# A change to a kernel

A Trainium2 kernel in raw Bass. Each change is traced through the code before it is run; then its result is given, and at the end why.

## The inputs

From the reference program:

~~~python
D_MODEL = 1024
BATCH = 1
SEQ = 128
DEPTH = 2
DEC_BATCH = 1
DEC_SEQ = 512
PAST_LEN = 256
GRID_W = 64
N_HEADS = 8
KV_HEADS = 2
HEAD_DIM = 64
Q_GROUP = N_HEADS // KV_HEADS
WINDOW = 128
BLOCK = 128
ROPE_THETA = 10000.0
R_HEADS = 8
R_HEAD = 64
RW = R_HEADS * R_HEAD
LORA_W = 64
LORA_A = 64
LORA_G = 128
ATT_Q = N_HEADS * HEAD_DIM
ATT_KV = KV_HEADS * HEAD_DIM
D_IN = ATT_Q + 2 * ATT_KV + 3 * RW
MIX_W = ATT_Q + RW
D_FF = 2816
N_EXPERTS = 8
TOP_K = 2
D_FF_EXPERT = 1408
N_DENSE = (DEPTH + 1) // 2
N_MOE = DEPTH // 2
NORM_EPS = 1e-6
GN_EPS = 64e-5
NEG_INF = -1e30
kernel_name = 'hybrid_dit_rwkv7_swa_prefix_step'
_drawn_inputs = setup_inputs
def setup_inputs(seed: int = 0) -> dict:
    key = jax.random.key(seed)
    ks = iter(jax.random.split(key, 48))
    def nrm(shape, scale):
        return jax.random.normal(next(ks), shape, jnp.float32) * scale
    D = D_MODEL
    return {
        'x_prompt': nrm((BATCH, SEQ, D), 1.0),
        'x_sample': nrm((DEC_BATCH, DEC_SEQ, D), 1.0),
        'cache_k': nrm((DEC_BATCH, DEPTH, PAST_LEN, KV_HEADS, HEAD_DIM), 1.0),
        'cache_v': nrm((DEC_BATCH, DEPTH, PAST_LEN, KV_HEADS, HEAD_DIM), 1.0),
        'state_rwkv': nrm((DEC_BATCH, DEPTH, 2, R_HEADS, R_HEAD, R_HEAD), 0.5),
        'c': nrm((DEC_BATCH, D), 1.0),
        'c_ctx': nrm((D,), 1.0),
        'w_mod': nrm((DEPTH, D, 6 * D), 0.5 * D ** -0.5),
        'b_mod': nrm((DEPTH, 6 * D), 0.02),
        'g_pre_mix': 1.0 + nrm((DEPTH, D), 0.1),
        'g_post_mix': 1.0 + nrm((DEPTH, D), 0.1),
        'g_pre_ffn': 1.0 + nrm((DEPTH, D), 0.1),
        'g_post_ffn': 1.0 + nrm((DEPTH, D), 0.1),
        'w_in': nrm((DEPTH, D, D_IN), D ** -0.5),
        'mu_shift': 0.5 + nrm((DEPTH, 3 * RW), 0.1),
        'w_o': nrm((DEPTH, MIX_W, D), MIX_W ** -0.5),
        'attn_sink': nrm((DEPTH, N_HEADS), 0.5),
        'rw_w0': -0.5 + nrm((DEPTH, 2, RW), 0.5),
        'rw_w1': nrm((DEPTH, 2, D, LORA_W), D ** -0.5),
        'rw_w2': nrm((DEPTH, 2, LORA_W, RW), 0.1 * LORA_W ** -0.5),
        'rw_a0': nrm((DEPTH, 2, RW), 0.5),
        'rw_a1': nrm((DEPTH, 2, D, LORA_A), D ** -0.5),
        'rw_a2': nrm((DEPTH, 2, LORA_A, RW), 0.5 * LORA_A ** -0.5),
        'rw_g1': nrm((DEPTH, D, LORA_G), D ** -0.5),
        'rw_g2': nrm((DEPTH, LORA_G, RW), LORA_G ** -0.5),
        'rw_k_k': 0.85 + nrm((DEPTH, RW), 0.05),
        'rw_k_a': 1.0 + nrm((DEPTH, RW), 0.05),
        'rw_r_k': nrm((DEPTH, R_HEADS, R_HEAD), 0.1),
        'rw_ln_g': 1.0 + nrm((DEPTH, RW), 0.1),
        'rw_ln_b': nrm((DEPTH, RW), 0.02),
        'ffn_w1': nrm((N_DENSE, D, D_FF), D ** -0.5),
        'ffn_w3': nrm((N_DENSE, D, D_FF), D ** -0.5),
        'ffn_w2': nrm((N_DENSE, D_FF, D), D_FF ** -0.5),
        'moe_router': nrm((N_MOE, D, N_EXPERTS), D ** -0.5),
        'moe_w1': nrm((N_MOE, N_EXPERTS, D, D_FF_EXPERT), D ** -0.5),
        'moe_w3': nrm((N_MOE, N_EXPERTS, D, D_FF_EXPERT), D ** -0.5),
        'moe_w2': nrm((N_MOE, N_EXPERTS, D_FF_EXPERT, D), D_FF_EXPERT ** -0.5),
    }
def setup_inputs(seed=0):
    import zlib
    import numpy as np
    out = dict(_drawn_inputs(seed))
    spreads = {}
    factors = {'attn_sink': 28.2, 'rw_w1': 2.679, 'rw_w2': 3.21, 'rw_ln_b': 3.372}
    for name, (base, spread) in spreads.items():
        noise = np.random.default_rng([zlib.crc32(name.encode()), seed]).standard_normal(out[name].shape)
        drawn = base * np.exp(spread * noise) if base else spread * noise
        out[name] = __import__('jax').numpy.asarray(drawn.astype(out[name].dtype))
    for name, factor in factors.items():
        out[name] = (out[name] * factor).astype(out[name].dtype)
    return out
~~~

## The kernel

This version passes the check below. Parts that the changes do not touch are left out, as marked.

~~~python
from contextlib import ExitStack
import numpy as np
import concourse.bass as bass
from concourse import mybir
ALU = mybir.AluOpType
ACT = mybir.ActivationFunctionType
AX = mybir.AxisListType
F32 = mybir.dt.float32
F32R = mybir.dt.float32r
I32 = mybir.dt.int32
BF16 = mybir.dt.bfloat16
P = 128
D = 1024
KC = D // P
# ... lines 15 to 17 left out
NT = T // P
DEPTH = 2
PAST = 256
NH, KVH, HD = 8, 2, 64
# ... lines 22 to 31 left out
NE = 8
DFE = 1408
FT = DFF // P
FE = DFE // P
CAP = 256
RANK_CAP = [256, 240, 208, 192, 176, 160, 144, 128]
RANK_AT = [0, 1, 2, 3, 4, 5, 6, 7]
CAPS = [RANK_CAP[r] for r in RANK_AT]
# ... lines 40 to 48 left out
WO_B = 8
DENSE_B = 3 * FT
EXP_B = 3 * FE
# ... lines 52 to 56 left out
WO_AT = [4 * MOD_MID + PROJ_B, PROJ_AT[1] + PROJ_B + 4 * (2 * MOD_G - MOD_MID)]
FFN_AT = [WO_AT[0] + WO_B, WO_AT[1] + WO_B]
N_BLOCKS = FFN_AT[1] + NE * EXP_B
MOE_FIRST = N_BLOCKS - NE * EXP_B
# ... lines 61 to 78 left out
def constants():
# ... lines 80 to 86 left out
    for ch in range(P):
# ... lines 88 to 103 left out
    ch = i % HD
# ... lines 105 to 138 left out
        self.name, self.sem, self.count, self.last = name, sem, {}, None
    def sig(self, what):
        self.count[what] = self.count.get(what, 0) + 1
        self.last = (self.sem[what], self.count[what])
        return self.sem[what], 1
# ... lines 144 to 149 left out
def build(nc, blocks, x_all, small, cond, sinkrows, router, low2, cache_k, cache_v, state, consts,
          y_all, new_k, new_v, new_state, h_rows, y_rows, h_plain):
    ctx = ExitStack()
    with ctx:
# ... lines 154 to 180 left out
        ps = ctx.enter_context(nc.psum_tensor("ps", [P, 8, 512], F32))
        sem = {n: ctx.enter_context(nc.semaphore(n)) for n in SEMS}
# ... lines 183 to 300 left out
        w_ffn = take_r("w_ffn", 3 * D, b=3, d=D)
# ... lines 302 to 322 left out
        key, rank, pos, cap_e, eid, over_e, y_base = (take(NE) for _ in range(7))
# ... lines 324 to 330 left out
        htok = take(NT * D, i=NT, d=D)
        cursor[0] = 0
        htok_lo = take_r("htok_lo", NT * D, i=NT, d=D)
# ... lines 334 to 337 left out
        hg0 = take_r("hg0", 2 * KC * CAP, h=2, c=KC, s=CAP)
# ... lines 339 to 341 left out
        ge_hi = take_r("ge_hi", 2 * CAP, f=2, s=CAP)
        ge_lo = take_r("ge_lo", 2 * CAP, f=2, s=CAP)
        SEL_AT = cursor[0]
        sel = take_r("sel", NT * CAP, i=NT, s=CAP)
        selT = take_r("selT", 2 * T, s=2, t=T)
        sel_f = take(NT * CAP, i=NT, s=CAP)
# ... lines 348 to 351 left out
        htok_hi = take_r("htok_hi", NT * D, i=NT, d=D)
        cursor[0] = MIX_END
        hg1 = take_r("hg1", 2 * KC * CAP, h=2, c=KC, s=CAP)
        cursor[0] = ATT_AT
        htok_lo0 = take_r("htok_lo0", NT * D, i=NT, d=D)
        cursor[0] = FFN_END
        sel0 = take_r("sel0", NT * CAP, i=NT, s=CAP)
# ... lines 359 to 368 left out
        def hg(k):
            return hg1 if k < NE and k % 2 else hg0
        def slots(k):
            return CAPS[k] if k < NE else CAP
        def tiles(k):
            return [(s, min(P, slots(k) - P * s)) for s in range((slots(k) + P - 1) // P)]
# ... lines 375 to 382 left out
            return 4 + (2 * f + w) % 3
        def up_at(f, w):
# ... lines 385 to 390 stand in the diff
            return ps[:, bank, 0:2 * n].rearrange("p (h n) -> p n h", h=2)
        u_sum, v_sum = ftmp[:, 0, CAP:2 * CAP], ftmp[:, 1, CAP:2 * CAP]
# ... lines 393 to 398 left out
        flag_i = sb("flag_i", [1, 16], I32)
# ... lines 400 to 413 left out
        def mm_split(nc, dst, w_hi, w_lo, m_hi, m_lo, start, stop):
            nc.tensor.matmul(dst, w_hi, m_hi, start=start, stop=False)
            nc.tensor.matmul(dst, w_hi, m_lo, start=False, stop=False)
            return nc.tensor.matmul(dst, w_lo, m_hi, start=False, stop=stop)
        def mm640_split(nc, n, w_hi, w_lo, h_hi, h_lo, start, stop):
            for h in range(2):
                sl = slice(320 * h, 320 * h + 320)
                mm = mm_split(nc, pair_r(n)[:, sl], w_hi, w_lo, h_hi[:, sl], h_lo[:, sl], start, stop)
# ... lines 422 to 425 left out
        def MOE_SP(sp):
            def body():
                sp.wait_ge(sem["post_tmp"], post_before(3) + NT)
                sp.dma_start(htok[:, :, :], h_plain.rearrange("(i p) d -> p i d", p=P)).then_inc(sem["h_back"], 16)
                for m in range(2 * NE * EXP_B):
                    n = N_BLOCKS + m
                    sp.wait_ge(sem["block_used"], n - RING + 1)
                    sp.dma_start(ring[:, n % RING, :], blocks[MOE_FIRST + m % (NE * EXP_B)]).then_inc(ring_sem[n % RING], 16)
            with_flag(sp, flag_of(sp), body)
        def flag_of(eng):
            eng.wait_ge(sem["rt_rank"], 3)
            return eng.value_load(flag_i[0:1, 0:1], min_val=0, max_val=T + CAP)
        def with_flag(eng, r, body):
            with eng.If(r > CAP):
# ... lines 440 to 535 left out
        def decay_slots(u):
            return slice(0, 2) if u % 2 == 0 else slice(1, 3)
# ... lines 538 to 561 left out
        X_FFN = [2 * KC, 5 * KC]
# ... lines 563 to 572 left out
        def ffn_high(n):
            m, last = n - FFN_AT[0], n - FFN_AT[0] - DENSE_B + 3
# ... lines 575 to 578 left out
            return w_ffn[:, n % 3, :]
        def ff_blocks(g):
            return FFN_AT[0] + 3 * FF_GROUPS[g][0]
# ... lines 582 to 587 left out
        def norm_cols(g):
            return (slice(CTX, T), slice(512, 1024)) if g else (slice(0, CTX), slice(384, 512))
# ... lines 590 to 593 left out
        def _(sp):
            sp.dma_start(con[:, :], consts).then_inc(sem["consts_in"], 16)
            sp.dma_start(par[:, :], small).then_inc(sem["cond_in"], 16)
            sp.dma_start(condT[:, :, :], cond).then_inc(sem["cond_in"], 16)
            sp.dma_start(sink[:, :], sinkrows).then_inc(sem["cond_in"], 16)
            sp.dma_start(rout[:, :, :], router).then_inc(sem["cond_in"], 16)
            expert = []
# ... lines 601 to 607 stand in the diff
                    sp.dma_start(ring[:, n % RING, :], blocks[n]).then_inc(ring_sem[n % RING], 16)
                else:
                    p, c = divmod(n - MOE_FIRST, EXP_B)
                    sp.dma_start(ring[:, n % RING, :], blocks[bass.ds(expert[p] * EXP_B + (MOE_FIRST + c), 1)].rearrange("n p d -> p (n d)")).then_inc(ring_sem[n % RING], 16)
                if n == 3:
                    sp.dma_start(x[:, :, :], x_all.rearrange("(i p) d -> p i d", p=P)).then_inc(sem["x_in"], 16)
            MOE_SP(sp)
        @block.tensor
        def _(pe):
# ... lines 617 to 639 left out
            def mod_block(q, bank):
                b = blk()
                for j in range(2):
                    kc = 2 * q + j
                    t = kc % 4
                    mm = nc.tensor.matmul(ps[32 * t:32 * t + 32, bank, :], cond32[:, kc, :], b[:, j * 512:(j + 1) * 512], start=kc < 4, stop=kc >= 4)
                mm.then_inc(sem["block_used"], 1)
                used[0] += 1
            def mod_turn(m, bank):
                pe.wait_ge(sem["mod_row"], m + 1)
                for j in range(4):
                    mm = nc.tensor.matmul(ps[:, bank, 2 * j:2 * j + 2], modrow[:, j * P:(j + 1) * P], C("turn"), start=True, stop=True)
# ... lines 652 to 674 left out
            def norm_into(k, first, w_h, hi):
                for kc in range(KC + 2):
# ... lines 677 to 679 left out
                    if j >= 0:
                        if j == 0:
                            w_l = first_split()
                        pe.wait_ge(sem["x_lo"], first + j + 1)
# ... lines 684 to 1101 left out
            def wo_first(l, i, fc):
                if i == 0:
                    pe.wait_ge(sem["x_lo"], X_FFN[l] - WO_B + fc + 1)
# ... lines 1105 to 1217 left out
            def ff_last(g, f0, f1):
                first, n = used[0], (f1 - f0) // 2
                held = [(ffn_high(first + d), ring_lo[:, (first + d) % RING, :]) for d in range(2 * n)]
                for i in range(NT):
                    tok = slice(i * P, (i + 1) * P)
                    def part(h, f):
                        w_h, w_l = held[n * h + (f - f0) // 2]
                        half = slice(f % 2 * 512, (f % 2 + 1) * 512)
# ... lines 1226 to 1245 left out
            def route_phase():
# ... lines 1247 to 1259 left out
                nc.tensor.matmul(ps[:, 1, 0:NT * NE], C("before"), msk.rearrange("p i e -> p (i e)"), start=True, stop=False, skip_group_check=True)
                for j in range(NT):
                    n = NT - j
                    mm = nc.tensor.matmul(ps[:, 1, (j + 1) * NE:(NT + 1) * NE].rearrange("p (n e) -> p n e", e=NE), C("ones"),
                                          msk[:, j, :].unsqueeze(1).broadcast_to([P, n, NE]), start=False, stop=j == NT - 1, skip_group_check=True)
                mm.then_inc(sem["rt_cum"], 1)
                tokens(4)
            def logits(first):
                pe.wait_ge(sem["rt_w"], 1)
                for kc in range(first, first + 4):
                    pe.wait_ge(sem["norm_ev_act"], KC * 3 + kc + 1)
                    pe.wait_ge(sem["norm_ev_dve"], KC * 3 + kc + 1)
                    r = slice(32 * (kc - first), 32 * (kc - first) + 32)
# ... lines 1273 to 1276 left out
            def tokens(i):
                if i >= 3:
                    pe.wait_ge(sem["htok_ev"], i - 2)
# ... lines 1280 to 1298 stand in the diff
                    pe.wait_ge(sem["selt_ev"], turns_before(n) + 1)
                for i in range(NT):
                    mm = nc.tensor.transpose(pair640(3 if n else 1)[:, i * P:(i + 1) * P], sel_f[:, i, s * P:(s + 1) * P], ident)
                mm.then_inc(sem["selt_tr"], 1)
            def up(k, f):
                m, n = hg(k), slots(k)
                for w in range(2):
                    if 2 * f + w >= 3:
                        pe.wait_ge(sem["up_ev"], up_before(k, f, w) - 2)
# ... lines 1308 to 1313 stand in the diff
                    done(mm)
            def down(k, g):
                pe.wait_ge(sem["eh_lo"], hidden_before(k) + g + 1)
                w_h, w_l = split_blk(w_ffn)
                for s, rows in tiles(k):
                    r = slice(s * P, s * P + rows)
                    for h in range(2):
                        half = slice(h * 512, (h + 1) * 512)
# ... lines 1322 to 1324 left out
            def combine(n):
                for i in range(NT):
# ... lines 1327 to 1329 left out
                    for h in range(2):
# ... lines 1331 to 1335 left out
                        for s in range(2 if n else LAST_TILES):
                            half = slice(h * 512, (h + 1) * 512)
                            w = selT[:, s, i * P:(i + 1) * P]
                            nc.tensor.matmul(ps[:, 6 + m % 2, :], w, ye_hi[:, s, half], start=s == 0, stop=False)
                            mm = nc.tensor.matmul(ps[:, 6 + m % 2, :], w, ye_lo[:, s, half], start=False, stop=s == (1 if n else LAST_TILES - 1))
# ... lines 1341 to 1348 stand in the diff
                    if f >= 1:
                        if f == 1 and e >= 1:
# ... lines 1351 to 1353 left out
                    if kc is not None:
                        if kc == 0:
                            pe.wait_ge(sem["hg_in"], 16 * (e + 1))
                        else:
                            pe.wait_ge(sem["gat_lo"], KC * (e + 1) + kc)
                        for s, _ in tiles(e + 1):
                            mm = nc.tensor.transpose(ps[:, 7, s * P:(s + 1) * P], gt[:, s, kc * P:(kc + 1) * P], ident)
                        mm.then_inc(sem["gat_mm"], 1)
                    if e == NE - 1 and 8 <= f < 8 + LAST_TILES:
                        pe.wait_ge(sem["sel_dve"], 2)
# ... lines 1364 to 1367 left out
            def moe_pass(k, n):
                gather(k, n)
# ... lines 1370 to 1373 left out
                pe.wait_ge(sem["gat_lo"], KC * (k + 1))
# ... lines 1375 to 1405 left out
        def _(act):
# ... lines 1407 to 1416 left out
            def w_hi(high, n):
                slots = high.shape[1]
                act.wait_ge(ring_sem[n % RING], 16 * (n // RING + 1))
                act.wait_ge(sem["block_used"], n - slots + 1)
                A(high[:, n % slots, :], ring[:, n % RING, :], ACT.Copy).then_inc(*E.sig("w_hi"))
            def mod_row(m, bank):
# ... lines 1423 to 1425 left out
                A(modrow[:, :], ps[:, bank, :], ACT.Copy).then_inc(*E.sig("mod_row"))
# ... lines 1427 to 1659 left out
            def wo_weight(l, fc):
                n = WO_AT[l] + fc
                act.wait_ge(ring_sem[n % RING], 16 * (n // RING + 1))
                A(w_wo[:, fc, :], ring[:, n % RING, :], ACT.Copy).then_inc(*E.sig("w_hi"))
# ... lines 1664 to 1705 left out
            def wo_phase(l):
# ... lines 1707 to 1730 left out
                if l == 0:
# ... lines 1732 to 1734 left out
                    w_first_hi(FFN_AT[0] + 1)
# ... lines 1736 to 1739 left out
            def w_first_hi(n):
                act.wait_ge(ring_sem[n % RING], 16 * (n // RING + 1))
                act.wait_ge(sem["block_used"], n - 1)
                A(ffn_high(n), ring[:, n % RING, :], ACT.Copy).then_inc(*E.sig("w_hi"))
# ... lines 1744 to 1753 left out
            def dense_phase(l):
                first = FFN_AT[l]
# ... lines 1756 to 1773 left out
                for i in range(NT):
                    for h in range(2):
                        half = slice(h * 512, (h + 1) * 512)
# ... lines 1777 to 1785 left out
            def ff_w_hi(n):
                act.wait_ge(ring_sem[n % RING], 16 * (n // RING + 1))
                act.wait_ge(sem["block_used"], min(n - 2, FFN_AT[0] + DENSE_B - 6))
                A(ffn_high(n), ring[:, n % RING, :], ACT.Copy).then_inc(*E.sig("w_hi"))
            def route_phase():
                act.wait_ge(sem["rt_lg"], 1)
                A(logit_rows, pair640(0), ACT.Copy).then_inc(*E.sig("rt_row"))
                for i in range(NT):
                    act.wait_ge(sem["htok_tr"], i + 1)
# ... lines 1795 to 1801 stand in the diff
                    A(gate[:, j, :], lg[:, j, :], ACT.Exp, bias=rstat[:, j:j + 1]).then_inc(*E.sig("rt_exp"))
# ... lines 1803 to 1811 stand in the diff
            def hidden(k, f, more):
                first, n = FFN_AT[1] + k * EXP_B, slots(k)
                w_hi(w_ffn, first + up_at(f, 0) + 3)
# ... lines 1815 to 1818 left out
                if more or f < FE - 1:
                    w_hi(w_ffn, first + up_at(f, 1) + 3)
                act.wait_ge(sem["eh_g"], hidden_before(k) + f + 1)
                A(ge_hi[:, f % 2, 0:n], v_sum[:, 0:n], ACT.Copy).then_inc(*E.sig("eh_hi"))
                if f >= 1 and (more or f < FE - 1):
                    w_hi(w_ffn, first + up_at(f, 1) + 4)
# ... lines 1825 to 1836 stand in the diff
                        fin_diags(4 * (f - 2), 4 * (f - 1))
                first = FFN_AT[1] + e * EXP_B
                act.wait_ge(sem["block_used"], first + EXP_B)
                if e < NE - 1:
# ... lines 1841 to 1845 left out
                    w_hi(w_ffn, first + EXP_B + 2)
# ... lines 1847 to 1849 left out
                for n in range(2 * n_tiles):
                    A(ye_hi[:, n // 2, (n % 2) * 512:(n % 2 + 1) * 512], ps[:, n, :], ACT.Copy).then_inc(*E.sig("ey_ev"))
# ... lines 1852 to 1858 stand in the diff
                    hidden(k, f, k not in LAST_PASS)
                act.wait_ge(sem["block_used"], first + EXP_B)
                out_hi(2)
                if k not in LAST_PASS:
                    w_hi(w_ffn, first + EXP_B + 2)
            for l in range(DEPTH):
# ... lines 1865 to 1878 left out
                else:
# ... lines 1880 to 1885 left out
                    def body():
                        next_phase()
                        act.wait_ge(sem["h_back"], 16)
                        for n in range(3):
                            w_hi(w_ffn, N_BLOCKS + n)
# ... lines 1891 to 1897 left out
        def _(dve):
# ... lines 1899 to 1910 left out
            def w_lo(high, n):
                split[0] += 1
                dve.wait_ge(sem["w_hi"], split[0])
                dve.wait_ge(ring_sem[n % RING], 16 * (n // RING + 1))
                V.tensor_tensor(ring_lo[:, n % RING, :], ring[:, n % RING, :], high[:, n % high.shape[1], :], ALU.subtract).then_inc(*E.sig("w_lo"))
            def x_lo(low, x_f, high):
                x_split[0] += 1
                dve.wait_ge(sem["x_hi"], x_split[0])
                V.tensor_tensor(low, x_f, high, ALU.subtract).then_inc(*E.sig("x_lo"))
            def mod_bias(m, bank):
# ... lines 1921 to 1938 left out
                    V.scalar_tensor_tensor(tiny[:, 16:32], tiny[:, 0:16], 1.0, cf, ALU.add, ALU.mult).then_inc(*E.sig("dve_step"))
# ... lines 1940 to 1988 left out
                        V.tensor_tensor(sh[:, 0:CTX], pr[:, 0:128], pr[:, 2:130], ALU.add).then_inc(*E.sig("dve_step"))
                        V.tensor_tensor(sh[:, CTX:T], pr[:, 129:641], pr[:, 131:643], ALU.add).then_inc(*E.sig("dve_step"))
# ... lines 1991 to 2005 left out
                V.tensor_tensor(stat(t, 4), stat(t, 2), stat(t, 3), ALU.add).then_inc(*E.sig("dve_step"))
# ... lines 2007 to 2021 left out
            def att_phase(l):
                sinks = sink[:, l * NH:(l + 1) * NH].rearrange("p (g c) -> p c g", g=2)
                for t in range(N_ATT + 4):
                    if 2 <= t < N_ATT + 2:
                        divide(l, t - 2)
                    if t < N_ATT:
                        dve.wait_ge(sem["at_s"], l * N_ATT + t + 1)
                        V.tensor_reduce(by_tile(stat(t, 4)) if t < N_CTXU else stat(t, 4), scores_of(t), AX.X, ALU.max).then_inc(*E.sig("dve_step"))
                        dve.wait_ge(*E.own_last())
                        V.tensor_tensor(by_tile(stat(t, 1)), by_tile(stat(t, 4)), sinks[:, query_tiles(t), :], ALU.max).then_inc(*E.sig("dve_step"))
                        dve.wait_ge(*E.own_last())
                        V.tensor_scalar(stat(t, 0), stat(t, 1), -1.0, None, ALU.mult).then_inc(*E.sig("dve_step"))
                        V.tensor_tensor(by_tile(stat(t, 1)), sinks[:, query_tiles(t), :], by_tile(stat(t, 1)), ALU.subtract).then_inc(*E.sig("at_max"))
# ... lines 2035 to 2050 left out
                V.tensor_scalar(t.bitcast(I32), v.bitcast(I32), 1, None, ALU.logical_shift_right).then_inc(*E.sig("dve_step"))
                dve.wait_ge(*E.own_last())
                V.tensor_scalar(r.bitcast(I32), t.bitcast(I32), -1.0, float(0x5F3759DF), ALU.mult, ALU.add).then_inc(*E.sig("dve_step"))
                for k in range(4):
                    dve.wait_ge(*E.own_last())
                    V.scalar_tensor_tensor(t, r, -0.5, r, ALU.mult, ALU.mult).then_inc(*E.sig("dve_step"))
                    dve.wait_ge(*E.own_last())
                    V.tensor_tensor(t, t, v, ALU.mult).then_inc(*E.sig("dve_step"))
# ... lines 2059 to 2079 left out
                V.tensor_tensor(by_head(at_dst[:, t, :, :]), src[:, :, :, w, :], spread5(C(up), len(tiles)), ALU.mult).then_inc(*E.sig("dve_step"))
# ... lines 2081 to 2176 left out
                    V.scalar_tensor_tensor(b_dec[:, :], kdt[:, :], 1.0, kk, ALU.add, ALU.mult).then_inc(*E.sig("dve_step"))
# ... lines 2178 to 2202 left out
            def wo_weight(l, fc):
                n = WO_AT[l] + fc
                split[0] += 1
                dve.wait_ge(sem["w_hi"], split[0])
                dve.wait_ge(ring_sem[n % RING], 16 * (n // RING + 1))
                V.tensor_tensor(ring_lo[:, n % RING, :], ring[:, n % RING, :], w_wo[:, fc, :], ALU.subtract).then_inc(*E.sig("w_lo"))
            def gn_center(l, c, src):
                y = oT[:, 4 + c, :]
                dve.wait_ge(sem["gn_mean_mm"], l * NPAIR + c + 1)
                V.tensor_tensor(y, y, pair640(src), ALU.subtract).then_inc(*E.sig("gn_cent"))
# ... lines 2213 to 2268 left out
                V.tensor_scalar(pstat[:, i:i + 1], pstat[:, i:i + 1], 1.0 / D, NORM_EPS, ALU.mult, ALU.add).then_inc(*E.sig("dve_step"))
# ... lines 2270 to 2281 left out
                V.tensor_scalar(nstat[:, i:i + 1], nstat[:, i:i + 1], 1.0 / D, NORM_EPS, ALU.mult, ALU.add).then_inc(*E.sig("dve_step"))
# ... lines 2283 to 2288 left out
            def wo_phase(l):
# ... lines 2290 to 2297 left out
                if l == 0:
                    for n in (FFN_AT[0], FFN_AT[0] + 1):
                        split[0] += 1
                        dve.wait_ge(sem["w_hi"], split[0])
                        dve.wait_ge(ring_sem[n % RING], 16 * (n // RING + 1))
                        V.tensor_tensor(ring_lo[:, n % RING, :], ring[:, n % RING, :], ffn_high(n), ALU.subtract).then_inc(*E.sig("w_lo"))
# ... lines 2304 to 2307 left out
            def dense_phase(l):
                first = FFN_AT[l]
                ff_w_lo(first + 2)
                for g, (f0, f1) in enumerate(FF_GROUPS):
                    last = g == len(FF_GROUPS) - 1
                    for f in range(f0, f1):
                        n = ff_blocks(g) + 2 * (f - f0)
                        dve.wait_ge(sem["eh_th"], f + 1)
                        V.scalar_tensor_tensor(ftmp[:, f % 2, :], ftmp[:, f % 2, :], 1.0, pair_r(ff_pair(g, f, 0)), ALU.add, ALU.mult).then_inc(*E.sig("dve_step"))
# ... lines 2317 to 2320 left out
                        V.tensor_tensor(g_lo[:, f - f0, :], g_f[:, f - f0, :], g_hi[:, f - f0, :], ALU.subtract).then_inc(*E.sig("eh_lo"))
# ... lines 2322 to 2336 left out
                for i in range(NT):
                    vec = ff_vec[:, min(i, 1), :]
                    for h in range(2):
                        half = slice(h * 512, (h + 1) * 512)
# ... lines 2341 to 2350 left out
            def ff_w_lo(n):
                split[0] += 1
                dve.wait_ge(sem["w_hi"], split[0])
                dve.wait_ge(ring_sem[n % RING], 16 * (n // RING + 1))
                V.tensor_tensor(ring_lo[:, n % RING, :], ring[:, n % RING, :], ffn_high(n), ALU.subtract).then_inc(*E.sig("w_lo"))
            def sum_half(g, h, used):
                dve.wait_ge(sem["block_used"], used)
                half = slice(h * 512, (h + 1) * 512)
# ... lines 2359 to 2364 left out
            def route_phase():
                dve.wait_ge(sem["rt_mm"], 1)
                V.tensor_copy(lg, ps[:, 0, 0:40].rearrange("p (i e) -> p i e", i=NT)).then_inc(*E.sig("dve_step"))
# ... lines 2368 to 2371 left out
                V.tensor_scalar(rstat[:, 0:5], m8[:, :, 0], -1.0, None, ALU.mult).then_inc(*E.sig("dve_step"))
                V.tensor_tensor(msk, lg, m8[:, :, 1:2].broadcast_to([P, NT, NE]), ALU.is_ge).then_inc(*E.sig("rt_max"))
                for i in range(2):
                    x_lo(htok_lo0[:, i, :], htok[:, i, :], htok_hi[:, i, :])
                dve.wait_ge(sem["rt_cum"], 1)
                V.scalar_tensor_tensor(rk, ps[:, 1, 0:40].rearrange("p (i e) -> p i e", i=NT), 1.0, msk, ALU.add, ALU.mult).then_inc(*E.sig("dve_step"))
                V.scalar_tensor_tensor(key, ps[:, 1, 40:48], float(NE), C("iota")[:, 0:NE], ALU.mult, ALU.subtract).then_inc(*E.sig("dve_step"))
                dve.wait_ge(*E.own_last())
                V.tensor_tensor(above, key.unsqueeze(1).broadcast_to([P, NE, NE]), key.unsqueeze(2).broadcast_to([P, NE, NE]), ALU.is_gt).then_inc(*E.sig("dve_step"))
                V.tensor_scalar(rk, rk, -1.0, None, ALU.add).then_inc(*E.sig("rt_rank"))
                dve.wait_ge(*E.own_last_of("dve_step"))
                V.tensor_reduce(rank, above, AX.X, ALU.add).then_inc(*E.sig("dve_step"))
# ... lines 2384 to 2391 left out
                V.tensor_reduce(eid, ptmp[:, 0].rearrange("p e q -> p q e"), AX.X, ALU.add).then_inc(*E.sig("dve_step"))
                V.tensor_reduce(rstat[:, 20:25], mtmp, AX.X, ALU.add).then_inc(*E.sig("dve_step"))
# ... lines 2394 to 2402 stand in the diff
                V.tensor_reduce(y_base, ptmp[:, 1], AX.X, ALU.add).then_inc(*E.sig("dve_step"))
                V.tensor_reduce(rstat[:, 16:17], over_e, AX.X, ALU.max).then_inc(*E.sig("dve_step"))
# ... lines 2405 to 2412 stand in the diff
                V.scalar_tensor_tensor(dst, ranks, 1.0, place[:, :, p].unsqueeze(1).broadcast_to([P, NT, NE]), ALU.add, ALU.mult).then_inc(*E.sig("dve_step"))
            def gates():
                dve.wait_ge(sem["rt_exp"], NT)
                V.tensor_tensor(gate, gate, msk, ALU.mult).then_inc(*E.sig("dve_step"))
                dve.wait_ge(*E.own_last())
                V.tensor_reduce(rstat[:, 5:10], gate, AX.X, ALU.add).then_inc(*E.sig("dve_step"))
# ... lines 2419 to 2426 left out
                V.scalar_tensor_tensor(posn, pos.unsqueeze(1).broadcast_to(wide), float(ROWS), rk, ALU.mult, ALU.add).then_inc(*E.sig("dve_step"))
                dve.wait_ge(*E.own_last())
                V.scalar_tensor_tensor(posn, posn, 1.0, msk, ALU.add, ALU.mult).then_inc(*E.sig("dve_step"))
                dve.wait_ge(*E.own_last())
                V.tensor_reduce(pick[:, 1, :], posn, AX.X, ALU.max).then_inc(*E.sig("dve_step"))
                V.tensor_scalar(posm, posn, -1.0, float(2 * NE * ROWS), ALU.mult, ALU.add).then_inc(*E.sig("dve_step"))
                dve.wait_ge(*E.own_last())
                V.tensor_tensor(posm, posm, msk, ALU.mult).then_inc(*E.sig("dve_step"))
                dve.wait_ge(*E.own_last())
                V.tensor_reduce(pick[:, 0, :], posm, AX.X, ALU.max).then_inc(*E.sig("dve_step"))
                dve.wait_ge(*E.own_last())
                V.tensor_scalar(pick[:, 0, :], pick[:, 0, :], -1.0, float(2 * NE * ROWS), ALU.mult, ALU.add).then_inc(*E.sig("dve_step"))
                dve.wait_ge(*E.own_last())
                V.tensor_scalar(send_i, pick, -1.0, None, ALU.add).then_inc(*E.sig("ix_ev"))
            def weights():
# ... lines 2442 to 2444 left out
                V.tensor_tensor(posm, gate, place[:, :, NE - 1].unsqueeze(1).broadcast_to(wide), ALU.mult).then_inc(*E.sig("dve_step"))
                V.tensor_tensor(main, rk, cap_e.unsqueeze(1).broadcast_to(wide), ALU.is_lt).then_inc(*E.sig("dve_step"))
                dve.wait_ge(*E.own_last())
                V.tensor_reduce(last_rk, mtmp, AX.X, ALU.add).then_inc(*E.sig("dve_step"))
                V.tensor_reduce(last_gate, posm, AX.X, ALU.add).then_inc(*E.sig("dve_step"))
                V.tensor_tensor(main, main, msk, ALU.mult).then_inc(*E.sig("dve_step"))
                V.tensor_tensor(yrow, rk, y_base.unsqueeze(1).broadcast_to(wide), ALU.add).then_inc(*E.sig("dve_step"))
                dve.wait_ge(*E.own_last())
                V.scalar_tensor_tensor(main, pos.unsqueeze(1).broadcast_to(wide), float(NE - 1), main, ALU.is_lt, ALU.mult).then_inc(*E.sig("dve_step"))
                dve.wait_ge(*E.own_last())
                for w in range(2):
                    V.tensor_tensor(posm, posn, pick[:, w, :].unsqueeze(2).broadcast_to(wide), ALU.is_equal).then_inc(*E.sig("dve_step"))
                    dve.wait_ge(*E.own_last())
                    V.tensor_tensor(posm, posm, main, ALU.mult).then_inc(*E.sig("dve_step"))
                    dve.wait_ge(*E.own_last())
                    V.tensor_tensor(mtmp, posm, gate, ALU.mult).then_inc(*E.sig("dve_step"))
                    V.tensor_tensor(posm, posm, yrow, ALU.mult).then_inc(*E.sig("dve_step"))
                    dve.wait_ge(*E.own_last())
                    V.tensor_reduce(wgt[:, w, :], mtmp, AX.X, ALU.add).then_inc(*E.sig("dve_step"))
# ... lines 2464 to 2467 left out
            def moe_start(low):
                for i in range(NT):
                    x_lo(low[:, i, :], htok[:, i, :], htok_hi[:, i, :])
            def select(k, n, e, base):
                dve.wait_ge(sem["gat_mm"], KC * k)
# ... lines 2473 to 2475 left out
                for i in range(NT):
                    V.tensor_scalar(sel[:, i, :], C("iota"), rstat[:, 20 + i:21 + i], None, ALU.is_equal).then_inc(*E.sig("dve_step"))
                for i in range(NT):
                    ins = V.tensor_scalar(sel_f[:, i, :], C("iota"), rstat[:, 20 + i:21 + i], None, ALU.is_equal)
                    ins.then_inc(*E.sig("sel_dve" if i == NT - 1 else "dve_step"))
            def select_last():
                dve.wait_ge(sem["gat_mm"], NE * KC)
# ... lines 2483 to 2492 stand in the diff
                dve.wait_ge(sem["block_used"], first + up_at(f, 0) + 1)
                V.tensor_reduce(u, summed(up_bank(f, 0), n), AX.X, ALU.add).then_inc(*E.sig("up_ev"))
                w_lo(w_ffn, first + up_at(f, 0) + 3)
# ... lines 2496 to 2503 left out
                if more or f < FE - 1:
                    w_lo(w_ffn, first + up_at(f, 1) + 3)
                dve.wait_ge(sem["eh_hi"], hidden_before(k) + f + 1)
                dve.wait_ge(sem["eh_g"], hidden_before(k) + f + 1)
                V.tensor_tensor(ge_lo[:, f % 2, 0:n], v, ge_hi[:, f % 2, 0:n], ALU.subtract).then_inc(*E.sig("eh_lo"))
                if f >= 1 and (more or f < FE - 1):
                    w_lo(w_ffn, first + up_at(f, 1) + 4)
            def out_lo(n):
                for m in range(4 if n else 2 * LAST_TILES):
                    dve.wait_ge(sem["ey_ev"], out_before(n) + m + 1)
                    half = slice((m % 2) * 512, (m % 2 + 1) * 512)
                    V.tensor_tensor(ye_lo[:, m // 2, half], ps[:, m, :], ye_hi[:, m // 2, half], ALU.subtract).then_inc(*E.sig("ey_lo"))
# ... lines 2516 to 2528 left out
                V.scalar_tensor_tensor(fo[:, i, :], yback[:, i % 2, 1, :], wgt[:, 1, i:i + 1], fo[:, i, :], ALU.mult, ALU.add).then_inc(*E.sig("back_ev"))
            def moe_expert(e):
# ... lines 2531 to 2537 stand in the diff
                for f in range(FE):
# ... lines 2539 to 2545 stand in the diff
                        select_last()
                    if e == NE - 1 and 4 <= f < 4 + NT:
                        take_back(f - 4)
                if e < NE - 1:
                    w_lo(w_ffn, first + EXP_B + 2)
# ... lines 2551 to 2553 left out
            def moe_pass(k, n):
# ... lines 2555 to 2561 stand in the diff
                        select(k + 1, n + 1, (k + 1) % NE, CAP * ((k + 1) // NE - 1))
                out_lo(n)
                combine(n, e)
                if k not in LAST_PASS:
                    w_lo(w_ffn, first + EXP_B + 2)
            for l in range(DEPTH):
# ... lines 2568 to 2577 left out
                else:
# ... lines 2579 to 2583 left out
                    def body():
                        next_phase()
                        for n in range(3):
                            w_lo(w_ffn, N_BLOCKS + n)
                        V.tensor_tensor(rk, rk, cap_e.unsqueeze(1).broadcast_to([P, NT, NE]), ALU.subtract).then_inc(*E.sig("dve_step"))
                        dve.wait_ge(*E.own_last())
                        select(NE, 1, 0, 0)
                        moe_start(htok_lo)
# ... lines 2592 to 2599 left out
        def _(pool):
# ... lines 2601 to 2622 left out
            def moe_rows():
                pool.wait_ge(sem["ix_ev"], 1)
                for i in range(NT):
                    pool.wait_ge(sem["htok_ev"], i + 1)
# ... lines 2627 to 2629 left out
                pool.dma_start(h_plain.rearrange("(i p) d -> p i d", p=P), htok[:, :, :]).then_inc(sem["h_out"], 16)
                pool.wait_ge(sem["sent"], 16 * 2 * NT)
                def fetch(e):
                    pool.wait_ge(sem["gat_mm"], KC * e)
# ... lines 2634 to 2729 left out
def kernel(**a):
# ... lines 2731 to 2793 left out
    for name, v in ins.items():
        v = np.ascontiguousarray(v)
        arrays["in_" + name] = v
        args.append(nc.dram_tensor("in_" + name, v.shape, mybir.dt.from_np(v.dtype), kind="ExternalInput").ap())
    for name, shape in (("y_all", (T, D)), ("new_k", (DEPTH, CTX, KVH * HD)), ("new_v", (DEPTH, CTX, KVH * HD)),
                        ("new_state", (DEPTH, 2, NPAIR, P, HD))):
        args.append(nc.dram_tensor("out_" + name, shape, F32, kind="ExternalOutput").ap())
    for name, rows in (("h_rows", NE * ROWS), ("y_rows", Y_AT[NE - 1]), ("h_plain", T)):
        args.append(nc.dram_tensor(name, (rows, D), F32, kind="Internal").ap())
# ... lines 2803 to 2808 left out
~~~

## The check

Each version is built for the chip and then run in the instruction-level simulator with its race detector on. The run must end, and the outputs must be finite and agree with the reference within bounds. A version can fail by a data race, a semaphore race, a deadlock, NaN or inf, wrong values, a read of memory that it has not written, or a refusal by the build. The simulator fills memory that was never written with NaN and refuses most reads of bytes that still belong to an earlier tile. The race detector takes semaphore waits and drains, with what follows from them, as order. Queue order serves between TensorE's matmuls and transposes, except in the row-tile case below; on another engine it does not order a compute instruction's write after an earlier compute instruction's read, whatever the distance. It also counts as data races, when nothing orders them, two engines on one PSUM bank and 32-partition quadrant, reads included; two matmuls from different row tiles of one tiling mode into one bank and quadrant; and two Pool instructions in which different Q7 cores both read or both write the same 16 partitions, the cores being counted from each operand's start partition. A wait on an engine's compute instruction covers its earlier compute instructions. Most reads of SBUF or PSUM bytes last written under another tensor's name are refused, padding included.

## Change 1, to the kernel above

~~~diff
--- before.py
+++ after.py
@@ -385,6 +385,14 @@
             return 2 * f + w + max(0, f - 1)
         def up_before(k, f, w):
             return 2 * FE * k + 2 * f + w
+        def gathered(k, kc):
+            n = slots(k)
+            if k == 0:
+                return ps[:, kc % 4, (kc // 4) * CAP:(kc // 4) * CAP + n]
+            return ps[:, 7 if k < NE else 4 + kc % 2, 0:n]
+        FIRST_ORDER = (0, 4, 1, 5, 2, 6, 3, 7)
+        def gathered_no(k, kc):
+            return KC * k + (2 * (kc % 4) + 2 if k == 0 else kc + 1)
         def halves(bank, n):
             return ps[:, bank, 0:2 * n].rearrange("p (h n) -> p h n", h=2)
         def summed(bank, n):
@@ -601,7 +609,9 @@
             for n in range(N_BLOCKS):
                 if n == MOE_FIRST:
                     sp.wait_ge(sem["rt_rank"], 2)
-                    expert = [sp.value_load(flag_i[0:1, 1 + p:2 + p], min_val=0, max_val=NE - 1) for p in range(NE)]
+                if n >= MOE_FIRST and (n - MOE_FIRST) % EXP_B == 0:
+                    p = (n - MOE_FIRST) // EXP_B
+                    expert.append(sp.value_load(flag_i[0:1, 1 + p:2 + p], min_val=0, max_val=NE - 1))
                 if n >= RING:
                     sp.wait_ge(sem["block_used"], n - RING + 1)
                 if n < MOE_FIRST:
@@ -1280,19 +1290,28 @@
                 for kc in range(KC):
                     mm = nc.tensor.transpose(pair(1 + i % 3)[:, kc * P:(kc + 1) * P], hT_route[:, kc, i * P:(i + 1) * P], ident)
                 mm.then_inc(sem["htok_tr"], 1)
+            def gather_first():
+                pe.wait_ge(sem["sel_dve"], 1)
+                pe.wait_ge(sem["htok_ev"], 4)
+                for i in range(NT):
+                    pe.wait_ge(sem["x_lo"], X_FFN[1] + i + 1)
+                    for kc in FIRST_ORDER:
+                        ch, dst = slice(kc * P, (kc + 1) * P), gathered(0, kc)
+                        nc.tensor.matmul(dst, htok_hi[:, i, ch], sel0[:, i, 0:CAPS[0]], start=i == 0 and kc < 4, stop=False, skip_group_check=True)
+                        mm = nc.tensor.matmul(dst, htok_lo0[:, i, ch], sel0[:, i, 0:CAPS[0]], start=False, stop=i == NT - 1, skip_group_check=True)
+                        if i == NT - 1:
+                            mm.then_inc(sem["gat_mm"], 1)
             def gather(k, n):
-                pe.wait_ge(sem["sel_dve"], n + 2 if n else 1)
-                if n <= 1:
-                    pe.wait_ge(sem["x_lo"], X_FFN[1] + (n + 1) * NT)
-                lo, pick_rows = (htok_lo0, sel0) if n == 0 else (htok_lo, sel)
+                pe.wait_ge(sem["sel_dve"], n + 2)
+                if n == 1:
+                    pe.wait_ge(sem["x_lo"], X_FFN[1] + 2 * NT)
                 for kc in range(KC):
-                    b = 4 + kc % 2
                     if kc >= 2:
                         pe.wait_ge(sem["gat_lo"], KC * k + kc - 1)
                     for i in range(NT):
                         ch = slice(kc * P, (kc + 1) * P)
-                        nc.tensor.matmul(ps[:, b, 0:CAP], htok_hi[:, i, ch], pick_rows[:, i, :], start=i == 0, stop=False)
-                        mm = nc.tensor.matmul(ps[:, b, 0:CAP], lo[:, i, ch], pick_rows[:, i, :], start=False, stop=i == NT - 1)
+                        nc.tensor.matmul(gathered(k, kc), htok_hi[:, i, ch], sel[:, i, :], start=i == 0, stop=False)
+                        mm = nc.tensor.matmul(gathered(k, kc), htok_lo[:, i, ch], sel[:, i, :], start=False, stop=i == NT - 1)
                     mm.then_inc(sem["gat_mm"], 1)
             def turn_sel(n, s):
                 if s == 1:
@@ -1308,6 +1327,8 @@
                     w_h, w_l = split_blk(w_ffn)
                     both = halves(up_bank(f, w), n)
                     for kc in range(KC):
+                        if k == 0 and f == 0 and w == 0:
+                            pe.wait_ge(sem["gat_lo"], kc + 1)
                         c = slice(kc * P, (kc + 1) * P)
                         nc.tensor.matmul(both, w_h[:, c], m[:, :, kc, 0:n], start=kc == 0, stop=False)
                         mm = nc.tensor.matmul(both[:, 0, :], w_l[:, c], m[:, 0, kc, 0:n], start=False, stop=kc == KC - 1)
@@ -1341,8 +1362,9 @@
                         mm.then_inc(sem["comb_mm"], 1)
             def moe_expert(e):
                 if e == 0:
-                    gather(0, 0)
-                pe.wait_ge(sem["gat_lo"], KC * (e + 1))
+                    gather_first()
+                else:
+                    pe.wait_ge(sem["gat_lo"], KC * (e + 1))
                 for f in range(FE + 1):
                     if f < FE:
                         up(e, f)
@@ -1795,7 +1817,7 @@
                     A(htok[:, i, :], pair(1 + i % 3), ACT.Copy).then_inc(*E.sig("htok_ev"))
                     act.wait_ge(sem["htok_ev"], i + 1)
                     A(htok_hi[:, i, :], htok[:, i, :], ACT.Copy).then_inc(*E.sig("x_hi"))
-                for n in range(3):
+                for n in range(2):
                     w_hi(w_ffn, FFN_AT[1] + n)
                 act.wait_ge(sem["rt_max"], 1)
                 for j in range(NT):
@@ -1803,9 +1825,11 @@
             def moe_start():
                 for i in range(NT):
                     A(htok_hi[:, i, :], htok[:, i, :], ACT.Copy).then_inc(*E.sig("x_hi"))
-            def gather_ev(k, kc, bank):
-                act.wait_ge(sem["gat_mm"], KC * k + kc + 1)
-                A(hg(k)[:, 0, kc, 0:slots(k)], ps[:, bank, 0:slots(k)], ACT.Copy).then_inc(*E.sig("gat_ev"))
+            def gather_ev(k, kc):
+                act.wait_ge(sem["gat_mm"], gathered_no(k, kc))
+                if k == 0 and kc >= 4:
+                    act.wait_ge(sem["gat_lo"], kc - 3)
+                A(hg(k)[:, 0, kc, 0:slots(k)], gathered(k, kc), ACT.Copy).then_inc(*E.sig("gat_ev"))
             def turn_ev(n, s):
                 act.wait_ge(sem["selt_tr"], turns_before(n) + s + 1)
                 A(selT[:, s, :], pair640(3 if n else 1), ACT.Copy).then_inc(*E.sig("selt_ev"))
@@ -1825,12 +1849,14 @@
             def moe_expert(e):
                 if e == 0:
                     for kc in range(KC):
-                        gather_ev(0, kc, 4 + kc % 2)
+                        gather_ev(0, kc)
+                        if kc == 3:
+                            w_hi(w_ffn, FFN_AT[1] + 2)
                 for f in range(FE):
                     hidden(e, f, e < NE - 1)
                     kc = early(e, f)
                     if kc is not None:
-                        gather_ev(e + 1, kc, 7)
+                        gather_ev(e + 1, kc)
                     if e == NE - 1 and 8 <= f < 8 + LAST_TILES:
                         turn_ev(0, f - 8)
                     if e == NE - 1 and 2 <= f < 6:
@@ -1852,7 +1878,7 @@
             def moe_pass(k, n):
                 first = FFN_AT[1] + k * EXP_B
                 for kc in range(KC):
-                    gather_ev(k, kc, 4 + kc % 2)
+                    gather_ev(k, kc)
                 for s in range(2):
                     turn_ev(n, s)
                 for f in range(FE):
@@ -2394,9 +2420,11 @@
                 V.tensor_reduce(cap_e, ptmp[:, 1], AX.X, ALU.add).then_inc(*E.sig("dve_step"))
                 dve.wait_ge(*E.own_last())
                 V.tensor_copy(flag_i[0:1, 1:1 + NE], eid[0:1, :]).then_inc(*E.sig("rt_rank"))
+                V.tensor_tensor(over_e, ps[:, 1, 40:48], cap_e, ALU.subtract).then_inc(*E.sig("dve_step"))
                 for i in range(NT):
                     V.tensor_scalar(sel0[:, i, :], C("iota"), 1.0, rstat[:, 20 + i:21 + i], ALU.add, ALU.is_equal).then_inc(*E.sig("sel_dve" if i == NT - 1 else "dve_step"))
-                V.tensor_tensor(over_e, ps[:, 1, 40:48], cap_e, ALU.subtract).then_inc(*E.sig("dve_step"))
+                for i in range(2, NT):
+                    x_lo(htok_lo0[:, i, :], htok[:, i, :], htok_hi[:, i, :])
                 V.tensor_tensor(ptmp[:, 0], place, C("iota")[:, 0:NE].unsqueeze(1).broadcast_to([P, NE, NE]), ALU.mult).then_inc(*E.sig("dve_step"))
                 V.tensor_tensor(ptmp[:, 1], place, C("y_at").unsqueeze(1).broadcast_to([P, NE, NE]), ALU.mult).then_inc(*E.sig("dve_step"))
                 dve.wait_ge(*E.own_last())
@@ -2405,8 +2433,6 @@
                 V.tensor_reduce(pos, ptmp[:, 0], AX.X, ALU.add).then_inc(*E.sig("dve_step"))
                 dve.wait_ge(*E.own_last())
                 V.tensor_scalar(flag_i[0:1, 0:1], rstat[0:1, 16:17], float(CAP), None, ALU.add).then_inc(*E.sig("rt_rank"))
-                for i in range(2, NT):
-                    x_lo(htok_lo0[:, i, :], htok[:, i, :], htok_hi[:, i, :])
                 places()
                 w_lo(w_ffn, FFN_AT[1])
             def at_place(dst, ranks, p):
@@ -2483,10 +2509,10 @@
                 for i in range(NT):
                     ins = V.tensor_scalar(sel_f[:, i, 0:LAST_TILES * P], C("iota")[:, 0:LAST_TILES * P], 1.0, last_rk[:, i:i + 1], ALU.add, ALU.is_equal)
                     ins.then_inc(*E.sig("sel_dve" if i == NT - 1 else "dve_step"))
-            def gather_lo(k, kc, bank):
+            def gather_lo(k, kc):
                 dve.wait_ge(sem["gat_ev"], KC * k + kc + 1)
                 m, n = hg(k), slots(k)
-                V.tensor_tensor(m[:, 1, kc, 0:n], ps[:, bank, 0:n], m[:, 0, kc, 0:n], ALU.subtract).then_inc(*E.sig("gat_lo"))
+                V.tensor_tensor(m[:, 1, kc, 0:n], gathered(k, kc), m[:, 0, kc, 0:n], ALU.subtract).then_inc(*E.sig("gat_lo"))
             def hidden(k, f, more):
                 first, n = FFN_AT[1] + k * EXP_B, slots(k)
                 t, u, v = ftmp[:, f % 2, 0:n], u_sum[:, 0:n], v_sum[:, 0:n]
@@ -2531,7 +2557,7 @@
                 first = FFN_AT[1] + e * EXP_B
                 if e == 0:
                     for kc in range(KC):
-                        gather_lo(0, kc, 4 + kc % 2)
+                        gather_lo(0, kc)
                         if kc in (3, 7):
                             w_lo(w_ffn, first + 1 + kc // 4)
                     gates()
@@ -2539,7 +2565,7 @@
                     hidden(e, f, e < NE - 1)
                     kc = early(e, f)
                     if kc is not None:
-                        gather_lo(e + 1, kc, 7)
+                        gather_lo(e + 1, kc)
                     if e == 1 and f == 1:
                         weights()
                     if e == NE - 1 and f == 2:
@@ -2555,7 +2581,7 @@
                 e = k % NE
                 first = FFN_AT[1] + k * EXP_B
                 for kc in range(KC):
-                    gather_lo(k, kc, 4 + kc % 2)
+                    gather_lo(k, kc)
                 for f in range(FE):
                     hidden(k, f, k not in LAST_PASS)
                     if f == FE // 2 and k not in LAST_PASS:
~~~

### Trace

**Step 1. The hunks in order.**
- `gathered`, `FIRST_ORDER`, `gathered_no`: new PSUM places for k=0, being banks 0-3 with two halves each. Experts 1-7 stay on bank 7 and passes on banks 4/5.
- SP: each expert number is loaded at that expert's first block instead of all eight at `MOE_FIRST`.
- PE: `gather_first` (waits `sel_dve`, `htok_ev`, `x_lo`; increments `gat_mm`); `gather` now serves passes only; `up` gains `gat_lo` waits for the first block; `moe_expert(0)` loses its full `gat_lo` wait.
- ACT: route does two `w_hi` instead of three; `gather_ev` gets new counts and a `gat_lo` wait; the third `w_hi` comes after kc=3.
- DVE: `over_e` moves before `sel0`; `x_lo` for i=2..4 moves before the `ptmp` products; `gather_lo` reads `gathered`.

**Step 2. Shapes and has_written bits.** `CAPS[0]` is 256, so kc=0 takes bank 0 columns 0-255 and kc=4 takes bank 0 columns 256-511; kc=3 and kc=7 fill bank 3 the same way. Does sharing a bank lose a partial sum? `start=i == 0 and kc < 4` raises the flag for kc 0-3 at i=0 only. In `FIRST_ORDER` kc=0 comes first and clears bank 0's bits. Its low-part matmul then accumulates, and kc=4 (no start) finds clear bits at columns 256-511 and overwrites. For i=1..4 nothing carries start, so both halves add. The Trainium skill's PSUM page gives this as a working idiom: `first_mm` only on the first matmul in the bank, with disjoint columns. All 128 partitions are written. `skip_group_check=True` stands on both calls. The sums are right.

**Step 3. gat_mm counts.** At i=4 the increments come in the order kc = 0,4,1,5,2,6,3,7. `gathered_no(0, kc)` is 2(kc%4)+2: kc=0 and 4 wait for 2, kc=1 and 5 for 4, kc=3 and 7 for 8. Each value means both halves of that bank are finished, so PE is on a later bank when ACT reads. The total is 8, so KC*k for k=1 is unchanged: `gathered_no(1,0)` is 9. The fetch and `select` waits keep their meaning, since the eighth increment is PE's last gather matmul.

**Step 4. ACT against DVE on banks 0-3.** ACT reads kc 0-3 from banks 0,1,2,3. DVE reads kc after `gat_ev` kc+1, so while DVE is on bank 0, ACT has moved to bank 1 or later. Can ACT return to bank 0 early? For kc=4, `act.wait_ge(sem["gat_lo"], kc - 3)` is gat_lo>=1, so DVE's read of kc=0 is done. For kc=7 it is gat_lo>=4, covering bank 3. DVE's kc=4 read follows `gat_ev` 5, by which time ACT is on bank 1. No bank is shared at one time.

**Step 5. Who last held banks 0-3 before `gather_first`?** Bank 1: `over_e` reads `ps[:, 1, 40:48]` on DVE. It would conflict if it stayed after `sel0`; in the new order it precedes the last `sel0` write, which signals `sel_dve`. PE waits `sel_dve` 1, which covers it, along with the `rk`, `key` and `lg` reads. Banks 2,3: `tokens` writes `pair(1 + i % 3)`. With pairs as two consecutive banks, i=0 and 3 use 2,3; i=1 and 4 use 4,5; i=2 uses 6,7. ACT's read for i=3 signals `htok_ev` 4, and `pe.wait_ge(sem["htok_ev"], 4)` is there. ACT's read of `pair640(0)` signals `rt_row` ahead of the logits being used, and `lg` is copied after `rt_mm`; the line where PE waits for `rt_row` is left out.

**Step 6. Banks 4-6 for `up(0,0)`.** Bank 4 was last read by ACT for i=4 (`htok_ev` 5), which is not waited for directly. At i=4 `gather_first` waits x_lo `X_FFN[1] + 5`. That `x_lo` waits the fifth `x_hi`, which ACT issues after `act.wait_ge(sem["htok_ev"], i + 1)`. The chain orders it. Banks 5 and 6 follow by the same chain.

**Step 7. Operands of the first gather.** `htok_hi[:, i]` and `htok_lo0[:, i]` are covered by `x_lo` i+1, since `x_lo` itself follows `x_hi`. All five `sel0` rows are covered by `sel_dve`. Names match their writers.

**Step 8. `up` without the full wait.** For k=0, f=0, w=0 PE waits gat_lo kc+1 before reading `m[:, :, kc, 0:n]`. kc=0 needs 1 and kc=7 needs 8; `gat_lo` follows `gat_ev`, so both halves are written. Later w and f come after that loop in PE order. Is `down(0,0)`, which writes banks 0-3, safe? PE has already seen gat_lo 8, so both readers are done.

**Step 9. Can the waits form a cycle?** ACT after kc=3 runs `w_hi(FFN_AT[1]+2)`: it needs block_used >= FFN_AT[1], reached when every earlier block is used, and the ring load, which SP issues after rt_rank 2. ACT kc=4 then needs gat_lo 1. DVE after kc=3 runs `w_lo(first+1)`, whose `w_hi` is already done in route; after kc=7 `w_lo(first+2)`, whose `w_hi` came after kc=3. The w_hi order 0,1,2 matches DVE's `split` count. PE's first `up` needs `w_lo(FFN_AT[1])`, at the end of DVE's route and ahead of the gathers. No cycle appears. DVE's earlier `x_lo` for i=4 needs `tokens(4)`, which PE issues right after `rt_cum`; that needs only `rt_max` and `htok_ev` 2. It ends.

**Step 10. DVE order among the moved lines.** `over_e` reads `cap_e` after the own_last wait that stands before the `flag_i` copy, so the read is covered. The `ptmp` products are followed by an own_last wait before `y_base` and the max of `over_e`. `pos` is reduced before the own_last wait ahead of the flag write, so `places` reading `pos` does not depend on the removed `x_lo` signals. The opening lines of `places` are left out. Whether `htok_lo0` shares bytes with `ptmp` or `place` is in left-out lines; rows 0 and 1 were already written before these, and `place` outlives `htok_lo0`'s writes in both orders.

**Step 11. SP.** At n = MOE_FIRST, p=0 is appended after rt_rank 2; at n = MOE_FIRST+33 p=1; last p=7. `expert[p]` exists at each use. The rt_rank 3 write touches element 0 only, so no byte read here changes.

**Step 12. Passes.** `moe_pass` uses n>=1, so dropping the n=0 branches is harmless: n=1 waits sel_dve 3 and x_lo +10. `gathered(8, kc)` gives banks 4/5 with 256 columns as before, and its count is 64+kc+1.

**Step 13. Weighing.** No fault was followed to a failure. The riskiest new access is the first gather's write of bank 1 against DVE's `over_e` read, closed by that read's move before the `sel_dve` signal; next is ACT's return to bank 0, closed by `act.wait_ge(sem["gat_lo"], kc - 3)`. What remains open is unseen memory overlap. The forecast is a pass.

Verdict before the run: it passes the check (chance of passing: 88 in 100).

### Result

The version passed the check. It also gave the right result on a Trainium2 chip.

## Why change 1 passed

A near version failed with a data race:

~~~text
PsumBankConflict: PSUM bank conflict (core 0): Activation READ(ps) and the earlier PE WRITE(ps) both use PSUM bank 0, partitions 0-31, and nothing orders them: the earlier instruction is PE instruction #15585 and engine Activation is only synchronized with PE instructions through #15583.
Prior Instruction I-21125 :  PE Matmult out=[dt.float32@ps_set+256:[[4096, 128], [1, 256]]] in=[dt.float32r@sel0_74_set+1024:[[1280, 128], [1, 256]], dt.float32r@htok_lo0_73_set+4608:[[5120, 128], [1, 128]]] start_tensor_calc=False stop_tensor_calc=True tile_size=(128, 128) tile_position=(0, 0)  update:S[gat_mm]++1
[cut]
~~~

From that version to this one:

~~~diff
--- before.py
+++ after.py
@@ -393,5 +393,5 @@
         FIRST_ORDER = (0, 4, 1, 5, 2, 6, 3, 7)
         def gathered_no(k, kc):
-            return KC * k + (FIRST_ORDER.index(kc) if k == 0 else kc) + 1
+            return KC * k + (2 * (kc % 4) + 2 if k == 0 else kc + 1)
         def halves(bank, n):
             return ps[:, bank, 0:2 * n].rearrange("p (h n) -> p h n", h=2)
@@ -1828,4 +1828,6 @@
             def gather_ev(k, kc):
                 act.wait_ge(sem["gat_mm"], gathered_no(k, kc))
+                if k == 0 and kc >= 4:
+                    act.wait_ge(sem["gat_lo"], kc - 3)
                 A(hg(k)[:, 0, kc, 0:slots(k)], gathered(k, kc), ACT.Copy).then_inc(*E.sig("gat_ev"))
             def turn_ev(n, s):
~~~

Two gather results share each of banks 0 to 3: kc and kc+4 sit in columns 0-255 and 256-511. Engines must therefore stay apart by bank and quadrant, not by column; the PSUM page states this and the message applies it.

The line that keeps PE away is `2 * (kc % 4) + 2 if k == 0`: ACT's kc=0 read waits for `gat_mm` 2, so both halves are finished.

The near version used `FIRST_ORDER.index(kc)` plus 1, which is 1 for kc=0. ACT could read bank 0 while PE still wrote kc=4 there. The message names that write. `ps_set+256` is bank 0's second half, `sel0` offset 1024 is 4·256 (i=4), and `htok_lo0` offset 4608 is 4·1024+4·128 (i=4, kc=4). ACT was synchronized only through #15583, and the write was #15585. The printed Activation read is very likely kc=0's; its operands are cut.

The second hunk closes another pair. ACT's kc=4 read returns to bank 0, where DVE's kc=0 read may be running, and `act.wait_ge(sem["gat_lo"], kc - 3)` orders them. No run of a version with only the first hunk is shown.

The accumulation holds because only kc 0-3 at i=0 carry start, issued before their bank partner.

The trace in hindsight. The forecast was right. Step 3 decided it, with the counts 2, 4, 6, 8 per bank pair, and step 4 closed the ACT and DVE pair; the near run confirms step 3's risk directly. Step 13 ranks the `over_e` read first, while the failure shown came from the `gat_mm` count. Step 5's bank numbers rest on `pair` being two consecutive banks, which is not printed, and its `rt_row` wait is left out. Step 8's banks for `down` and step 10's sharing of `htok_lo0`, `ptmp` and `place` also rest on left-out lines. The pass means that the check found no conflict or overlap in those places.

To carry over. When two accumulation results are packed into one PSUM bank, make the first reader wait for the last writer of either half, and order the two reading engines by bank when one returns for the second half.
